# A change to a kernel

A Trainium2 kernel in raw Bass. Each change is traced through the code before it is run; then its result is given, and at the end why.

## The inputs

From the reference program:

~~~python
D_MODEL = 1024
BATCH = 1
SEQ = 256
DEPTH = 4
N_MIXERS = 3
HEAD_DIM = 64
PLE_DIM = 256
D_FF = 4 * D_MODEL
NORM_EPS = 1e-6
NEG_INF = -1e30
Q_BLOCK = 128
REL_BUCKETS = 32
REL_MAX_DIST = 128
REL_HEADS = D_MODEL // HEAD_DIM
DA_HEADS = D_MODEL // (2 * HEAD_DIM)
DA_IN = 3 * D_MODEL
NSA_HEADS = D_MODEL // HEAD_DIM
NSA_KV_GROUPS = 4
NSA_GROUP_SIZE = NSA_HEADS // NSA_KV_GROUPS
NSA_CMP_LEN = 32
NSA_CMP_STRIDE = 16
NSA_CMP_HIDDEN = 256
NSA_SEL_LEN = 64
NSA_TOP_N = 16
NSA_WINDOW = 512
NSA_Q_CHUNK = 64
NSA_FORCE_SCORE = 1e4
NSA_KV_DIM = NSA_KV_GROUPS * HEAD_DIM
NSA_IN = NSA_HEADS * HEAD_DIM + 6 * NSA_KV_DIM + 3 * NSA_HEADS
FOX_HEADS = D_MODEL // HEAD_DIM
FOX_IN = 3 * D_MODEL + FOX_HEADS
N_DA = (DEPTH + 2) // 3
N_NSA = (DEPTH + 1) // 3
N_FOX = DEPTH // 3
DEPTH_2 = 2
D_FF_2 = 2816
SSD_EXPAND = 2
SSD_D_INNER = SSD_EXPAND * D_MODEL
SSD_HEAD_DIM = 64
SSD_HEADS = SSD_D_INNER // SSD_HEAD_DIM
SSD_GROUPS = 4
SSD_HPG = SSD_HEADS // SSD_GROUPS
def setup_inputs(seed=0):
    out = dict(first_inputs(seed))
    for name, value in second_inputs(seed + 1).items():
        if name != "x":
            out[name + "_2"] = value
    return out
def setup_inputs(seed=0):
    import zlib
    import numpy as np
    out = dict(_drawn_inputs(seed))
    spreads = {}
    factors = {'da_subln': 2.905,
     'ln_ffn1_2': 8.0,
     'ln_mix_2': 7.162,
     'conv_b_2': 30.361,
     'd_skip_2': 28.112,
     'ssd_norm_2': 39.371,
     'q_lora_norm_2': 8.0,
     'kv_lora_norm_2': 8.0,
     'q_norm_2': 8.0,
     'k_norm_2': 8.0,
     'ln_ffn2_2': 8.0}
    for name, (base, spread) in spreads.items():
        noise = np.random.default_rng([zlib.crc32(name.encode()), seed]).standard_normal(out[name].shape)
        drawn = base * np.exp(spread * noise) if base else spread * noise
        out[name] = __import__('jax').numpy.asarray(drawn.astype(out[name].dtype))
    for name, factor in factors.items():
        out[name] = (out[name] * factor).astype(out[name].dtype)
    return out
~~~

## The kernel

This version passes the check below. Parts that the changes do not touch are left out, as marked.

~~~python
import math
from contextlib import ExitStack, contextmanager
import numpy as np
import concourse.bass as bass
from concourse import mybir
from concourse.alu_op_type import AluOpType as ALU
F32 = mybir.dt.float32
F32R = mybir.dt.float32r
I32 = mybir.dt.int32
ACT = mybir.ActivationFunctionType
AX = mybir.AxisListType
P = 128
D = 1024
S = 256
# ... lines 15 to 23 left out
NCMP = (S - 32) // 16 + 1
# ... lines 25 to 32 left out
        self.eng, self.n, self.per, self.i, self.last = eng, {}, {}, None, None
# ... lines 34 to 36 left out
        self.last = s
# ... lines 38 to 64 left out
def shape_constants():
# ... lines 66 to 83 left out
    cend = np.arange(NCMP)[None, None, :] * 16 + 31
    cmask = np.zeros((P, NT, 16), np.float32)
    cmask[:, :, :NCMP] = (t >= cend)
# ... lines 87 to 111 left out
def build(nc, d, out, stop=None):
    ctx = ExitStack()
    with ctx:
        sb = lambda n, s, dt=F32: ctx.enter_context(nc.sbuf_tensor(n, s, dt))
        sem = lambda n: ctx.enter_context(nc.semaphore(n))
# ... lines 117 to 123 left out
        ar = sb("ar", [P, 14336])
# ... lines 125 to 150 left out
        s_d = sem("s_d")
# ... lines 152 to 183 left out
        s_o = sem("s_o")
        s_od = sem("s_od")
# ... lines 186 to 220 left out
        s_yd = sem("s_yd")
        s_yk = sem("s_yk")
        s_ywa = sem("s_ywa")
        s_ywd = sem("s_ywd")
        s_qa = sem("s_qa")
        s_sr = sem("s_sr")
        s_kc = sem("s_kc")
        s_qc = sem("s_qc")
        s_tri = sem("s_tri")
        s_xr = sem("s_xr")
        s_xt = sem("s_xt")
        s_fr = sem("s_fr")
        s_km = sem("s_km")
        s_kd = sem("s_kd")
        s_ng = sem("s_ng")
        s_x0 = sem("s_x0")
        s_ga = sem("s_ga")
        s_gb = sem("s_gb")
        s_gur = sem("s_gur")
        s_gu = sem("s_gu")
        s_gz = sem("s_gz")
        s_gx = sem("s_gx")
        s_gg = sem("s_gg")
        s_cw = sem("s_cw")
        s_kv = sem("s_kv")
        s_cs = sem("s_cs")
        s_cm = sem("s_cm")
        s_cx = sem("s_cx")
        s_cp = sem("s_cp")
        s_ct = sem("s_ct")
        s_cc = sem("s_cc")
# ... lines 252 to 257 stand in the diff
            v = t[:, at:at + n]
            if len(shape) == 2:
                return v
            names = "abcd"[:len(shape) - 1]
            return v.rearrange(f"p ({' '.join(names)}) -> p {' '.join(names)}", **{c: s for c, s in zip(names[1:], shape[2:])})
        qk = view(ar, 0, [P, DC, 2, S])
        vv = view(ar, 4096, [P, NT, D])
        bias = view(ar, 6144, [P, H64, S])
        scb = view(ar, 10240, [P, 2, 2, 384])
        ptb = [view(ar, 11776, [P, 2, 384]), view(ar, 13568, [P, 2, 384])]
        otmp = view(ar, 12544, [P, 2, 2, P])
        orow = yT[:, :, :].rearrange("p c t -> p (c t)").rearrange("p (q n) -> p q n", q=NT)
        rr = view(ar, 13312, [P, 2, 2, S])
        hh = view(ar_r, 0, [P, 4, 2, S])
        hl = view(ar_r, 2048, [P, 4, 2, S])
        sq = view(ar, 0, [P, DC, S])
        tn = view(ar, 2048, [P, DC, S])
        sg = view(ar, 2048, [P, DC, S])
        pT = view(ar_r, 0, [P, 2, S])
        pTl = view(ar_r, 2048, [P, 2, S])
        prow = view(ar, 4096, [P, NT, S])
        std, r2 = view(sm, 608, [P, 2]), view(sm, 610, [P, 2])
        bank = lambda b: ps[:, b, :].rearrange("p (g t) -> p g t", g=2)
        def wv(t, slot, cols, kc):
            return t[:, slot, 0:kc * cols].rearrange("p (k n) -> p k n", n=cols)
        sizes = []
        landed = []
        read = {}
        def load(E, parts, size):
            n = E.m
            E.m += 1
            slot = n % NS
# ... lines 290 to 299 left out
        def sp_wide(E, w, cols, kc=DC):
# ... lines 301 to 317 left out
        def sp_glu(E, w13, w2, between=None):
# ... lines 319 to 323 left out
            for u in range(n):
# ... lines 325 to 327 left out
                if u == 4 and between is not None:
                    between(E)
# ... lines 330 to 359 left out
        def pe_T(E, xa, xb, b0, s, cols=S, kc=DC, k0=0, first=True, final=True, width=S, between=None):
            n, a, b = pe_block(E, cols, kc)
            nm = cols // P
            for m in range(nm):
# ... lines 364 to 371 left out
                if between is not None:
                    between(m)
# ... lines 374 to 382 left out
        def pe_wide(E, b0, s, between=None):
            n, a, b = pe_block(E, S, DC)
            for m in range(2):
# ... lines 386 to 393 left out
                if between is not None and m == 0:
                    between()
# ... lines 396 to 404 left out
        def pe_pair(E, b0, s, after=None, xa=ah, xb=al, first=True, final=True, s2=None):
# ... lines 406 to 418 left out
        def pe_rows(E, xa, xb, out, s, cols=512, kcs=(4, 4)):
# ... lines 420 to 436 left out
        def pe_sums(E, pair, pairs, b, at=0):
# ... lines 438 to 463 left out
        def act_square(E, pair, src, s=s_sq):
# ... lines 465 to 480 left out
        def act_normed(E, nch, b, oh, mid=0, hi=0):
# ... lines 482 to 489 left out
        def dve_normed(E, src, gcol, nch, b, oh, ol, mid=0, lo=0):
# ... lines 491 to 505 left out
        def act_scaled(E, gcol, squares=True, his=(), chunks=range(DC), freed=False):
# ... lines 507 to 527 left out
        def act_rows_post(E, gcol, squares, ahead):
            for _ in range(ahead):
# ... lines 530 to 549 left out
        def dve_rows_post(E, post, gcol, ahead):
            for _ in range(ahead):
# ... lines 552 to 577 left out
        def pe_rows_turned(E, held=0):
# ... lines 579 to 586 left out
        def pe_outs(E, late):
            for u in range(4):
                E.eng.wait_ge(s_ol, E.next(s_ol, 2))
                blk, a, b = pe_block(E, D, 2)
                for q in range(NT):
                    if u == 0 and q == 1:
                        E.eng.wait_ge(s_od, E.sofar(s_od))
# ... lines 594 to 607 left out
        def pe_down(E, u, n, s, after=None):
# ... lines 609 to 634 left out
        def pe_mlp(E):
            back, hs0 = E.n.get(s_hr, 0), E.n.get(s_hs, 0)
            def h(u, between=None):
# ... lines 638 to 641 left out
                pe_wide(E, 2 - 2 * (u % 2), s_md, between)
# ... lines 643 to 792 left out
        def pe_glu(E, s_up, final=False):
            base, tgs, hs0 = E.n.get(s_hr, 0), E.n.get(s_tg, 0), E.n.get(s_hs, 0)
            def h(u, between=None):
                if u >= 2:
                    E.eng.wait_ge(s_hs, hs0 + 2 * u - 3)
                pe_wide(E, 2, s_md, between)
# ... lines 799 to 835 left out
        def act_glu(E, final=False):
# ... lines 837 to 895 left out
        def dve_added(E, scale, gcol=None, los=(0, 0, 0, 1), s=s_x, ready=s_md, b0=4):
# ... lines 897 to 919 left out
        def pe_strip(E, kind, b, m, blk, s=s_mm):
# ... lines 921 to 923 left out
            for k in range(DC):
                if kind == "v":
# ... lines 926 to 930 left out
        def act_strip(E, kind, i, b, rooted="k", hi=True):
            if kind in rooted:
                E.skip(s_kd)
            else:
                E.eng.wait_ge(s_mm, E.next(s_mm))
                if kind == "v":
# ... lines 937 to 944 left out
        def dve_strip(E, kind, i, b):
            E.eng.wait_ge(s_km, E.next(s_km))
            nc.vector.tensor_tensor(qk[:, 2 * i:2 * i + 2, "qk".index(kind), :], bank(b), stb, ALU.mult).then_inc(s_kd, E.adds(s_kd))
# ... lines 948 to 961 left out
        def pe_attention_strips(E, score, value, wide, evicted, scd, rooted="k", tail=None):
            n, e, pc, od = 8, *(E.n.get(s, 0) for s in (s_e, s_pc, s_od))
# ... lines 964 to 972 left out
            def values(j):
                E.eng.wait_ge(s_pc, pc + j + 1)
                if j == n - 1:
                    E.eng.wait_ge(s_od, od + j - 1)
                elif j and j < n - 2:
                    E.eng.wait_ge(s_od, od + j)
                if j % 2 == 0:
                    E.eng.wait_ge(*evicted["v", j // 2])
                for c in range(2):
                    o = ps[:, 7 if j == n - 2 else 6, c * S:(c + 1) * S]
                    nc.tensor.matmul(o[:, 0:wide], ptb[j % 2][:, c, 0:P], value(j, c, 0), start=True, stop=True)
                    nc.tensor.matmul(o[:, P:P + wide], ptb[j % 2][:, c, P:2 * P], value(j, c, 0), start=True, stop=False)
                    mm = nc.tensor.matmul(o[:, P:P + wide], ptb[j % 2][:, c, 2 * P:], value(j, c, 1), start=False, stop=True)
# ... lines 986 to 993 left out
            for j in range(n):
# ... lines 995 to 1004 left out
                if j + 2 >= n and tail is not None:
                    tail(j + 2 - n, od)
# ... lines 1007 to 1012 left out
            for s in (s_e, s_pc, s_od):
# ... lines 1014 to 1017 left out
        def act_attention(E, n, squares=False, strips=None, rooted="k", deep=16, tail=None, middle=None, first=None):
# ... lines 1019 to 1027 left out
                nc.scalar.activation(ptb[j % 2][:, :, :], ps[:, 4:6, 0:384], ACT.Copy).then_inc(s_pc, E.adds(s_pc))
            def square(j):
                E.eng.wait_ge(s_od, E.next(s_od))
                if E.seen(s_hn, 1):
                    E.eng.wait_ge(s_hn, E.sofar(s_hn, 1))
                for q in range(NT):
                    act = nc.scalar.activation(osq[:, j % 2, q, :], o4[:, q, j, :], ACT.Square, accum_out=hs[:, 8 * q + j:8 * q + j + 1])
                act.then_inc(s_hn, E.adds(s_hn))
            exps(0)
            if first is not None:
                first()
            for j in range(n):
                if j < deep:
                    probs(j)
                if j + 1 < n:
                    exps(j + 1)
                if j + 2 >= n and tail is not None:
                    tail(j + 2 - n)
                if j >= deep:
                    probs(j)
                if callable(strips):
                    strips(j)
                else:
                    for kind, i in AHEAD[j]:
                        act_strip(E, kind, i, 7, rooted)
                if squares and j >= 2 and j + 3 != n:
                    square(j - 2)
                if squares and j + 4 == n:
                    square(j - 1)
                    middle()
            if squares:
                square(n - 2)
# ... lines 1060 to 1066 stand in the diff
                if j >= 2:
                    E.eng.wait_ge(s_pt, pt + j - 1)
                for q, (a, b) in enumerate(COLS):
                    w = b - a
                    scale = 0.125 if kind == "fox" else r8[:, q:q + 1]
                    tab = bias[:, 2 * (j % 8):2 * (j % 8) + 2, S - w:] if table else mask[:, S - w:].unsqueeze(1).to_broadcast([P, 2, w])
                    op = nc.vector.scalar_tensor_tensor(out=scb[:, j % 2, :, a:b], in0=ps[:, 2 * (j % 2):2 * (j % 2) + 2, a:b], scalar=scale, in1=tab,
                                                        op0=ALU.mult, op1=ALU.add)
                op.then_inc(s_scd, E.adds(s_scd))
                E.eng.wait_ge(s_scd, E.sofar(s_scd))
                for q, (a, b) in enumerate(COLS):
                    op = nc.vector.tensor_reduce(nm[:, j % 2, :, q], scb[:, j % 2, :, a:b], AX.X, ALU.max, negate=True)
                op.then_inc(s_mx, E.adds(s_mx))
            def out(j):
                r = rs[:, j % 2]
                E.eng.wait_ge(s_e, E.next(s_e))
                nc.vector.reciprocal(r, sums[:, j % 4]).then_inc(s_d, E.adds(s_d))
                E.eng.wait_ge(s_d, E.sofar(s_d))
                if kind == "da":
                    nc.vector.tensor_scalar(r[:, 1, :], r[:, 1, :], lamn[:, lamL[0]:lamL[0] + 1], None, ALU.mult).then_inc(s_d, E.adds(s_d))
                    E.eng.wait_ge(s_d, E.sofar(s_d))
                if kind == "nsa":
                    nc.vector.tensor_tensor(r, r, g6[:, :, j % 8, :, 1 + j // 8].rearrange("p q c -> p c q"), ALU.mult).then_inc(s_d, E.adds(s_d))
                    E.eng.wait_ge(s_d, E.sofar(s_d))
                E.eng.wait_ge(s_o, E.next(s_o))
                src = ps[:, 7 if strips is None and j == n - 2 else 6, :].rearrange("p (c q n) -> p c q n", c=2, q=NT)[:, :, :, 0:wide]
                rb = r.unsqueeze(3).to_broadcast([P, 2, NT, wide])
                if wide == P:
                    dst = orow.rearrange("p q (j c n) -> p c q j n", c=2, n=P)[:, :, :, j % 4, :]
                else:
                    dst = orow.rearrange("p q (j c n) -> p c q j n", c=2, n=64)[:, :, :, j % 8, :]
                if kind == "da":
                    nc.vector.tensor_tensor(otmp[:, :, :, :], src, rb, ALU.mult).then_inc(s_d, E.adds(s_d))
                    E.eng.wait_ge(s_d, E.sofar(s_d))
                    nc.vector.tensor_tensor(o4[:, :, j, :], otmp[:, 0], otmp[:, 1], ALU.add).then_inc(s_od, E.adds(s_od))
                elif kind == "nsa" and j >= 8:
                    t = otn
                    nc.vector.tensor_tensor(t, src, rb, ALU.mult).then_inc(s_d, E.adds(s_d))
                    E.eng.wait_ge(s_d, E.sofar(s_d))
                    nc.vector.tensor_tensor(dst, dst, t, ALU.add).then_inc(s_od, E.adds(s_od))
                else:
                    nc.vector.tensor_tensor(dst, src, rb, ALU.mult).then_inc(s_od, E.adds(s_od))
            if kind == "fox":
                dve_strip(E, "q", 1, 7)
            scaled(0)
            if strips is None:
                dve_lo(E)
            for j in range(n):
                if kind == "fox" and j:
                    for of, i in AHEAD[j - 1]:
                        if of == "q":
# ... lines 1118 to 1126 stand in the diff
                    if j + 1 == deep:
                        scaled(j + 2)
                else:
                    if j + 3 == n:
                        if middle is not None:
                            middle()
                        scaled(n - 1)
                    lows = len(AHEAD[j - 1] if j else FIRST[3:])
                    for _ in range(min(lows, 1)):
                        dve_lo(E)
                    for of, i in AHEAD[j]:
                        if of == "k":
                            dve_strip(E, of, i, 7)
                    for _ in range(lows - 1):
                        dve_lo(E)
            if tail is not None:
                tail()
            out(n - 1)
            E.skip(s_pt, n)
        def pe_scores_heads(keys_of, fox=False):
            def score(j, c, qs, keys, o):
                lo = slice(64 * c, 64 * c + 64)
                if fox:
                    nc.tensor.matmul(o, fsel[lo, j, :], fcl[lo, keys], start=True, stop=False)
                return nc.tensor.matmul(o, qk[lo, j % 8, 0, qs], keys_of(j)[lo, keys], start=not fox, stop=True)
            return score
        def pe_turn_bank(E, b, src):
            for c in (2 * b, 2 * b + 1):
                for q in range(NT):
                    o = ps[:, b, (c % 2) * S + q * P:(c % 2) * S + (q + 1) * P]
                    last = nc.tensor.transpose(o, src[:, q, c * P:(c + 1) * P], ident[:, :])
            last.then_inc(s_tp, E.adds(s_tp))
        def pe_turn_tail(E):
            def tail(i, od):
                E.eng.wait_ge(s_od, od + 4 + 2 * i)
# ... lines 1162 to 1165 left out
            return tail, late
        def act_turn(E, scale=1.0, oh=None, banks=range(4)):
# ... lines 1168 to 1174 left out
        def dve_turn(E, scale=1.0, oh=None, ol=None, banks=range(4)):
# ... lines 1176 to 1322 left out
        def sp_qkv(E, w, between=None, narrow=None):
            for n, (kind, i) in enumerate(FIRST + LATER):
                at = 1024 * "qkv".index(kind) + S * i
                sp_cols(E, w[:, at:at + S], S, DC)
                if n == 1:
                    if between is not None:
                        between(E)
                    if narrow is not None:
                        sp_cols(E, narrow, 16, 8)
        def pe_first(E, b, s=s_mm):
# ... lines 1333 to 1344 left out
        def pe_da(E, layer):
# ... lines 1346 to 1373 left out
            pe_attention_strips(E, score, lambda j, c, t: v4[:, t, j, :], P, evicted, scd, tail=lambda i, od: turned((i,)))
            E.skip(s_mixa, 2)
            return lambda: turned((2, 3))
        def act_da(E, layer):
            gain = lambda c: subl[:, layer // 3:layer // 3 + 1]
            def middle():
# ... lines 1380 to 1392 left out
            act_attention(E, 8, True, tail=lambda i: act_turn(E, gain, banks=(i,)), middle=middle, first=lambda: act_hi(E))
# ... lines 1394 to 1401 left out
        def dve_subln(E, half):
# ... lines 1403 to 1406 left out
            E.eng.wait_ge(s_od, E.sofar(s_od))
# ... lines 1408 to 1435 left out
        def pe_fox(E):
# ... lines 1437 to 1450 left out
            tail, late = pe_turn_tail(E)
            pe_scores(E, score, 0, scd)
            pe_attention_strips(E, score, lambda j, c, t: v4[:, t, j, 64 * c:64 * c + 64], 64, evicted, scd, "qk", tail)
# ... lines 1454 to 1460 left out
        def act_fox(E):
# ... lines 1462 to 1468 left out
            act_attention(E, 8, False, None, "qk", tail=lambda i: act_turn(E, banks=(i,)))
            act_turn(E, banks=(2, 3))
        def dve_fox(E):
# ... lines 1472 to 1484 left out
            E.eng.wait_ge(s_km, E.next(s_km))
            nc.vector.tensor_tensor(fx[h, :], ps[h, 2, 0:S], st[h, :], ALU.mult).then_inc(s_d, E.adds(s_d))
            E.eng.wait_ge(s_d, E.sofar(s_d))
            nc.vector.tensor_scalar(fx[h, :], fx[h, :], bfc[h, :], None, ALU.add).then_inc(s_d, E.adds(s_d))
            E.eng.wait_ge(s_d, E.sofar(s_d))
            nc.vector.tensor_scalar(fm[h, :], fx[h, :], 0.0, None, ALU.min).then_inc(s_d, E.adds(s_d))
            nc.vector.scalar_tensor_tensor(out=fn[h, :], in0=fx[h, :], scalar=-1.0, in1=fx[h, :], op0=ALU.mult, op1=ALU.min).then_inc(s_mix, E.adds(s_mix))
            dve_lo(E)
            E.eng.wait_ge(s_mixa, E.next(s_mixa))
            nc.vector.tensor_tensor(fm[h, :], fm[h, :], fn[h, :], ALU.subtract).then_inc(s_d, E.adds(s_d))
            E.eng.wait_ge(E.last, E.sofar(E.last))
            nc.vector.tensor_tensor_scan(fc[h, :], onesw[h, :], fm[h, :], 0.0, ALU.mult, ALU.add).then_inc(s_d, E.adds(s_d))
            E.eng.wait_ge(E.last, E.sofar(E.last))
            nc.vector.tensor_scalar(fc[h, :], fc[h, :], -8.0, None, ALU.mult).then_inc(s_d, E.adds(s_d))
            E.eng.wait_ge(E.last, E.sofar(E.last))
            for at in (0, 64):
                nc.vector.tensor_copy(fcl[at:at + H64, :], fc[h, :]).then_inc(s_d, E.adds(s_d))
            E.eng.wait_ge(E.last, E.sofar(E.last))
            for at in (32, 96):
                last = nc.vector.tensor_tensor(fcl[at:at + H64, :], fc[h, :], fcl[h, :].bitcast(F32), ALU.subtract)
            last.then_inc(s_go, E.adds(s_go))
            dve_lo(E)
            dve_attention(E, 8, "fox", False, 64, tail=lambda: dve_turn(E, banks=(0, 1)))
            dve_turn(E, banks=(2, 3))
        qn = lambda c: qk[:, c, 0, :]
        vsel = view(ar, 4096, [P, NT, DC, 64])
        vwin = view(ar, 5120, [P, NT, DC, 64])
        gat = [view(ar, at, [P, 16, 60]) for at in (10240, 11200)]
        otn = view(ar, 12544, [P, 2, NT, 64])
        gur = [view(ar, 5840, [P, S]), view(ar, 13280, [P, S])]
        gu, gz, ge = (view(ar, 5120 + 240 * k, [P, 2, 2, 60]) for k in range(3))
        pc = qk.rearrange("p (g v) a t -> p g v a t", v=2)[:, :, 0, 1, :].rearrange("p s (h n) -> p s h n", n=32)
        pcT = view(ar, 12800, [P, 4, P])
        vbd = view(ar, 4096, [P, 4, 4, 64])
        vcs = view(ar, 12544, [P, 4, 64])
        kcT = view(ar, 13312, [P, 2, 60])
        cmx, csm = view(ar, 13504, [P, 4, 8]), view(ar, 13536, [P, 4, 8])
        yf = yT[:, :, :].rearrange("p c t -> p (c t)")
        NSA_EV = ("q0", "ksel", "gates", "vsel", "c0", "c1", "q1", "q2", "q3", "kwin", "vwin")
        nsa_ev = {}
        gah, gal = [view(ar_r, 2048 * v, [P, 16, 60]) for v in range(2)], [view(ar_r, 2048 * v + 1024, [P, 16, 60]) for v in range(2)]
        blocks = ps[:, 7, :].rearrange("p (q h n) -> p q h n", q=NT, h=H64)
        def sp_nsa(E):
            w = d["nsa_w_in"][0]
            E.eng.wait_ge(s_x, 8)
            strip = lambda at: sp_cols(E, w[:, at:at + S], S, DC)
            strip(1024)
            strip(1280)
            strip(0)
            strip(1536)
            sp_cols(E, w[:, 2560:2608], 48, 8)
            strip(1792)
            for n in range(2):
                sp_wide(E, d["nsa_cmp_w1"][0, n], 256, 16)
            for i in range(1, 4):
                strip(S * i)
            strip(2048)
            strip(2304)
            sp_downs(E, d["nsa_w_out"][0])
        def pe_nsa(E):
            for name in NSA_EV:
                nsa_ev[name] = E.next(s_ev)
            scd, e, pcs, od = (E.n.get(s, 0) for s in (s_scd, s_e, s_pc, s_od))
            score = pe_scores_heads(lambda j: qk[:, 2 * (j % 8 // 2) + j // 8, 1, :])
            value = lambda j, c, t: (vsel if j < 8 else vwin)[:, t, j % 8, :]
            def evicted(name):
                E.eng.wait_ge(s_ev, nsa_ev[name])
            def hidden(n, b0):
                for h in range(2):
# ... lines 1554 to 1562 left out
            def compressed():
# ... lines 1564 to 1566 left out
                for g in range(4):
                    for k in range(2):
                        last = nc.tensor.matmul(ps[0:NCMP, 7, S + 64 * g:S + 64 * g + 64], ge[:, 1, k, g::4], cw2v[:, k, :], start=k == 0, stop=k == 1, skip_group_check=True)
                last.then_inc(s_cw, 1)
            def block_scores():
                for q in range(NT):
                    for j in range(8):
                        last = nc.tensor.matmul(blocks[:, q, 2 * j:2 * j + 2, 0:NCMP], qn(j)[:, q * P:(q + 1) * P], kcT[:, :, j // 2::4], start=True, stop=True)
# ... lines 1575 to 1580 left out
            def block_values(half):
                for g in (2 * half, 2 * half + 1):
                    last = nc.tensor.matmul(ps[:, 7, (g % 2) * S:(g % 2) * S + S], pcT[:, g, :], vbd[:, g, :, :].rearrange("p h n -> p (h n)"), start=True, stop=True)
# ... lines 1584 to 1592 left out
            def values(j):
                E.eng.wait_ge(s_pc, pcs + j + 1)
                if j:
                    E.eng.wait_ge(s_od, od + j)
# ... lines 1597 to 1621 left out
            for j in range(16):
                if j in (1, 3, 5, 7):
                    evicted({1: "q1", 3: "q2", 5: "q3", 7: "kwin"}[j])
                if j < 8:
                    pe_scores(E, score, j + 1, scd)
                if 7 <= j < 14:
                    pe_scores(E, score, j + 2, scd)
                if j in (0, 2, 4, 5, 6):
                    if j == 4:
                        E.eng.wait_ge(s_kv, 1)
                    elif j:
                        evicted({2: "q1", 5: "q3", 6: "kwin"}[j])
                    blk = pe_block(E, S, DC)
                    pe_strip(E, "v" if j == 6 else "q", 7, 0, blk)
                elif j == 3:
                    evicted("q2")
                    E.eng.wait_ge(s_gg, 1)
                    compressed()
                elif j == 7:
                    evicted("vwin")
                    block_scores()
                turn(j)
                if j in (0, 2, 4, 5, 6):
                    pe_strip(E, "v" if j == 6 else "q", 7, 1, blk, s_km if j == 5 else s_mm)
                elif j == 15:
                    E.eng.wait_ge(s_ca, 3)
                    for b in range(2):
                        pe_turn_bank(E, b, orow)
                if j == 0:
                    evicted("vsel")
                elif j == 9:
                    evicted("vwin")
                if j < 8:
                    values(j)
                elif j > 8:
                    values(j - 1)
                if j == 10:
                    E.eng.wait_ge(s_cp, 1)
                    block_turned(0)
                elif j == 11:
                    E.eng.wait_ge(s_cc, 1)
                    E.eng.wait_ge(s_vb, 1)
                    block_values(0)
                elif j == 12:
                    E.eng.wait_ge(s_ca, 1)
                    block_values(1)
                elif j == 13:
                    E.eng.wait_ge(s_ca, 2)
                    block_turned(1)
                elif j == 14:
                    E.eng.wait_ge(s_cc, 2)
                    block_values(0)
                elif j == 15:
                    block_values(1)
            values(15)
            E.skip(s_kd, 3)
            for s in (s_e, s_pc, s_od, s_scd):
                E.skip(s, 16)
            E.eng.wait_ge(s_ca, 4)
            def late():
                for b in range(2, 4):
                    pe_turn_bank(E, b, orow)
            return late
        def act_keys(E, v, b):
            for gp in range(2):
                src = ps[64 * gp:64 * gp + 64, b, :].rearrange("p (g t) -> p g t", g=2)
                for half in (slice(0, 64), slice(64, P)):
                    dst = qk[half].rearrange("p (g r v) a t -> p g r v a t", r=2, v=2)[:, :, gp, v, 1, :]
                    last = nc.scalar.activation(dst, src, ACT.Copy)
            last.then_inc(s_ev, E.adds(s_ev))
        def act_values(E, dst, b):
            for q in range(NT):
                for r in range(2):
                    last = nc.scalar.activation(dst[:, q].rearrange("p (g r) n -> p g r n", r=2)[:, :, r, :],
                                                bank(b)[:, q, :].rearrange("p (g n) -> p g n", g=4), ACT.Copy, scale=r2[:, q:q + 1])
            last.then_inc(s_ev, E.adds(s_ev))
        def gathered(v, half, gp, b):
            dst = gat[v].rearrange("p (b a) (n g r) -> p b a n g r", b=2, g=2, r=2)
            return dst[64 * half:64 * half + 64, b, :, :, :, gp].rearrange("p a n g -> p g n a")
        def act_nsa(E):
# ... lines 1702 to 1705 left out
            for gp in range(2):
                src = ps[64 * gp:64 * gp + 64, 0, :].rearrange("p (g n a t) -> p g n a t", g=2, a=8, t=2)
                for half in range(2):
                    for b in range(2):
                        last = nc.scalar.activation(gathered(0, half, gp, b), src[:, :, b:b + NCMP, :, half], ACT.Copy)
# ... lines 1711 to 1727 left out
            E.eng.wait_ge(s_mm, E.next(s_mm))
            act_values(E, vsel, 6)
            act_hi(E)
            act_hi(E)
            for n in range(2):
                E.eng.wait_ge(s_mm, E.next(s_mm))
                nc.scalar.activation(gur[n][0:60, :], ps[0:60, 7 - 4 * n, 0:S], ACT.Copy).then_inc(s_ev, E.adds(s_ev))
                if n == 0:
                    act_hi(E)
            E.eng.wait_ge(s_gur, 1)
            nc.scalar.activation(gu, ps[:, 5, 0:240].rearrange("p (v m n) -> p v m n", v=2, m=2), ACT.Copy).then_inc(s_gu, 1)
            def between(j):
                if j in (0, 2, 4):
                    i = j // 2 + 1
                    E.eng.wait_ge(s_mm, E.next(s_mm))
                    nc.scalar.activation(qk[:, 2 * i:2 * i + 2, 0, :], bank(7), ACT.Copy).then_inc(s_ev, E.adds(s_ev))
                elif j == 1:
                    E.eng.wait_ge(s_gz, 1)
                    nc.scalar.activation(ge, gz, ACT.Exp, scale=-2.0 * math.sqrt(2.0 / math.pi)).then_inc(s_gx, 1)
                elif j == 5:
                    E.eng.wait_ge(s_kd, E.next(s_kd))
                    act_keys(E, 1, 7)
                elif j == 6:
                    E.eng.wait_ge(s_mm, E.next(s_mm))
                    act_values(E, vwin, 7)
                elif j == 9:
                    E.eng.wait_ge(s_cm, 1)
                    nc.scalar.activation(pc[:, :, :, 0:NCMP], pc[:, :, :, 0:NCMP], ACT.Exp).then_inc(s_cx, 1)
                elif j in (10, 13):
                    E.eng.wait_ge(s_ct, {10: 1, 13: 2}[j])
                    nc.scalar.activation(pcT, ps[:, 7, :].rearrange("p (g n) -> p g n", g=4), ACT.Copy).then_inc(s_cc, 1)
                if j < 7:
# ... lines 1760 to 1765 stand in the diff
        def dve_nsa(E):
            dve_rstd(E)
            dve_score_root(E)
            nc.vector.tensor_scalar(nr2, r2, -1.0, None, ALU.mult).then_inc(s_ng, E.adds(s_ng))
            dve_lo(E)
            dve_spread(E, 3)
            dve_rooted(E, 0)
            E.eng.wait_ge(s_km, E.next(s_km))
            for gp in range(2):
                src = ps[64 * gp:64 * gp + 64, 1, :].rearrange("p (g n a t) -> p g n a t", g=2, a=8, t=2)
                root = st[64 * gp:64 * gp + 64, :].rearrange("p (n a t) -> p n a t", a=8, t=2)
                for half in range(2):
                    for b in range(2):
                        last = nc.vector.tensor_tensor(gathered(1, half, gp, b), src[:, :, b:b + NCMP, :, half],
                                                       root[:, b:b + NCMP, :, half].unsqueeze(1).to_broadcast([64, 2, NCMP, 8]), ALU.mult)
            last.then_inc(s_d, E.adds(s_d))
            dve_lo(E)
            E.eng.wait_ge(s_d, E.sofar(s_d))
            E.eng.wait_ge(s_ga, 1)
            for v in range(2):
                at = G2["nsa_cmp_pe"] + 16 * v
                nc.vector.tensor_tensor(gat[v], gat[v], g2[:, at:at + 16].unsqueeze(2).to_broadcast([P, 16, 60]), ALU.add).then_inc(s_gb, E.adds(s_gb))
            for v in range(2):
                E.eng.wait_ge(s_uh, E.next(s_uh))
                nc.vector.tensor_tensor(gal[v], gat[v], gah[v].bitcast(F32), ALU.subtract).then_inc(s_op, E.adds(s_op))
            dve_rooted(E, 5)
            for _ in range(2):
                dve_lo(E)
            E.eng.wait_ge(s_ev, nsa_ev["gates"])
            nc.vector.tensor_scalar(gates[:, :, :], gates[:, :, :], 1.0, None, ALU.add).then_inc(s_d, E.adds(s_d))
            E.eng.wait_ge(s_d, E.sofar(s_d))
            nc.vector.reciprocal(gates[:, :, :], gates[:, :, :]).then_inc(s_d, E.adds(s_d))
            for _ in range(4):
                dve_lo(E)
            p15 = pc[:, :, :, 0:NCMP]
            def step(op, *args, **kw):
                op(*args, **kw).then_inc(s_d, E.adds(s_d))
                E.eng.wait_ge(s_d, E.sofar(s_d))
            def added(i):
                o = orow[:, i // 2, 512 * (i % 2):512 * (i % 2) + 512]
                E.eng.wait_ge(s_od, E.sofar(s_od))
                E.eng.wait_ge(s_cv, i + 1)
                nc.vector.tensor_tensor(o, o, ps[:, 7, :], ALU.add).then_inc(s_ca, 1)
                E.eng.wait_ge(s_ca, i + 1)
            def between(j):
                if j == 0:
                    E.eng.wait_ge(s_gu, 1)
                    step(nc.vector.tensor_tensor, gz, gu, gu, ALU.mult)
                    step(nc.vector.tensor_scalar, gz, gz, 0.044715, 1.0, ALU.mult, ALU.add)
                    nc.vector.tensor_tensor(gz, gz, gu, ALU.mult).then_inc(s_gz, 1)
                elif j == 1:
                    E.eng.wait_ge(s_gx, 1)
                    step(nc.vector.tensor_scalar, ge, ge, 1.0, None, ALU.add)
                    step(nc.vector.reciprocal, ge, ge)
                    nc.vector.tensor_tensor(ge, ge, gu, ALU.mult).then_inc(s_gg, 1)
                elif j == 3:
                    E.eng.wait_ge(s_cw, 1)
                    step(nc.vector.memset, kcT, 0.0)
                    for c in range(2):
                        half = slice(64 * c, 64 * c + 64)
                        nc.vector.tensor_copy(kcT[half, c, :], ps[half, 7, 0:60])
                    nc.vector.tensor_copy(vcs[0:NCMP], ps[0:NCMP, 7, S:].rearrange("p (g n) -> p g n", g=4)).then_inc(s_kv, 1)
                if 0 < j < 8:
                    dve_lo(E)
                if j == 5:
                    dve_rooted(E, 7)
                elif j == 7:
# ... lines 1833 to 1842 stand in the diff
                        last = nc.vector.scalar_tensor_tensor(out=pc[:, a, :, 0:n], in0=blocks[:, q, h, 0:n], scalar=r8[:, q:q + 1],
                                                              in1=bias[:, h, 159 - P * q::16], op0=ALU.mult, op1=ALU.add)
                    last.then_inc(s_d, E.adds(s_d))
                    E.eng.wait_ge(s_d, E.sofar(s_d))
                    step(nc.vector.tensor_reduce, cmx, p15, AX.X, ALU.max)
                    nc.vector.tensor_tensor(p15, p15, cmx.unsqueeze(3).to_broadcast([P, 4, 8, NCMP]), ALU.subtract).then_inc(s_cm, 1)
                elif j == 9:
                    E.eng.wait_ge(s_cx, 1)
                    step(nc.vector.tensor_reduce, csm, p15, AX.X, ALU.add)
                    step(nc.vector.reciprocal, csm, csm)
                    step(nc.vector.tensor_tensor, csm.rearrange("p (q b) h -> p q b h", q=NT), csm.rearrange("p (q b) h -> p q b h", q=NT),
                         gates.rearrange("p q (a h b) -> p q a h b", a=2, b=3)[:, :, :, :, 0], ALU.mult)
                    for q in range(NT):
                        x = pc[:, 2 * q:2 * q + 2, :, 0:NCMP]
                        last = nc.vector.tensor_tensor(x, x, cmaskv[:, q, 0:NCMP].unsqueeze(1).unsqueeze(1).to_broadcast([P, 2, 8, NCMP]), ALU.mult)
                    last.then_inc(s_d, E.adds(s_d))
                    E.eng.wait_ge(s_d, E.sofar(s_d))
# ... lines 1860 to 1866 stand in the diff
        cin = view(ar, 6144, [P, 2, 2, 260])
        cout = view(ar, 7184, [P, 4, 2, S])
        cex = view(ar, 9232, [P, 2, 2, S])
        ee = view(ar, 6144, [P, 2, 8, P])
        stt = view(ar, 8208, [P, 512])
        reach = view(ar, 10256, [P, P])
        sides = view(ar, 10384, [P, 24])
        crow = view(ar, 10416, [P, P])
        pick = view(ar, 10544, [P, P])
        mixt = view(ar, 11952, [P, S])
        brow2 = view(ar, 10800, [P, 4, P])
        rws = view(ar, 11312, [P, 4, 32])
        xdw = view(ar, 11440, [P, 8, 64])
        xdt = view(ar, 12288, [P, 2, 8, 64])
        zt = view(ar, 13312, [P, 2, 512])
        sqk, sqq = view(ar, 12288, [P, 2, S]), view(ar, 12800, [P, 4, S])
        rk = view(ar, 13824, [P, 2, S])
        am = view(ar_r, 0, [P, 2, 8, P])
        stq = view(ar_r, 2048, [P, 2, 2, P])
        dhi = view(ar_r, 2560, [P, S])
        cw = view(sm, 16, [P, 120])
        dtb, alog = view(sm, 136, [P, 1]), view(sm, 137, [P, 1])
        dsk = view(sm, 138, [P, 32])
        s16 = view(sm, 556, [P, 16])
        ssum, ssd2, nrm = view(sm, 574, [P, 2, 4]), view(sm, 582, [P, 2]), view(sm, 584, [P, 6])
        posi = sb("posi", [P, NT], I32)
        dx, dm, dn, acT, wsT, eaT = (yf[:, 256 * k:256 * k + 256] for k in range(6))
        cqT = yf[:, 0:1024].rearrange("p (c t) -> p c t", t=S)
        ckT = yf[:, 1024:1536].rearrange("p (c t) -> p c t", t=S)
        krT = yf[:, 1536:1792]
        krr = view(ar, 13312, [P, NT, 64])
        bh, bl = view(ar_r, 0, [P, DC, S]), view(ar_r, 2048, [P, DC, S])
# ... lines 1899 to 2434 left out
        def pe_mla(E, layer):
# ... lines 2436 to 2498 left out
            scd, e, pc, od, sg = (E.n.get(s, 0) for s in (s_scd, s_e, s_pc, s_od, s_sg))
# ... lines 2500 to 2513 left out
            def values(j):
                E.eng.wait_ge(s_pc, pc + j + 1)
                if j:
                    E.eng.wait_ge(s_od, od + j)
# ... lines 2518 to 2523 left out
            def gate(j, between=None):
                if j:
                    E.eng.wait_ge(s_sg, sg + j)
                pe_T(E, ah, al, 7, s_mm, between=between)
# ... lines 2528 to 2543 left out
            def banks(m):
                if m == 0:
                    E.eng.wait_ge(s_od, od + 3)
                    for b in range(3):
                        pe_turn_bank(E, b, orow)
            def last_bank(k):
                if k == 2:
                    E.eng.wait_ge(s_od, od + 4)
# ... lines 2552 to 2554 left out
            for s in (s_scd, s_e, s_pc, s_od, s_sg):
# ... lines 2556 to 2720 left out
        def dve_mla(E, layer, gcol):
# ... lines 2722 to 2763 left out
            def out(j):
                r = rs[:, j % 2]
                E.eng.wait_ge(s_e, E.next(s_e))
                nc.vector.reciprocal(r, sums[:, j % 3]).then_inc(s_d, E.adds(s_d))
                E.eng.wait_ge(s_d, E.sofar(s_d))
                E.eng.wait_ge(s_o, E.next(s_o))
                src = ps[:, 6, :].rearrange("p (c q n) -> p c q n", c=2, q=NT)
                dst = orow.rearrange("p q (j c n) -> p c q j n", c=2, n=P)[:, :, :, j, :]
                nc.vector.tensor_tensor(dst, src, r.unsqueeze(3).to_broadcast([P, 2, NT, P]), ALU.mult).then_inc(s_od, E.adds(s_od))
# ... lines 2773 to 2837 left out
            dve_glu(E)
            dve_rows(E)
            dve_added(E, 0.5, None, (0, 0, 0, 0), s_x, s_yt, 0)
            dve_normed(E, xT, gg("ln_mix_2", layer, 8), DC, 3, ah, al, lo=1)
            dve_ssd(E, layer)
            dve_mla(E, layer, gg("ln_ffn2_2", layer, 8))
            dve_glu(E)
            if layer + 1 < DEPTH2:
                dve_rows(E)
                dve_added(E, 0.5, gg("ln_ffn1_2", layer + 1, 8), (0, 0, 0, 1), s_x, s_yt, 0)
            else:
                dve_fin(E)
        block = ctx.enter_context(nc.Block())
        @block.sync
        def _(eng):
            E = Track(eng)
            sp_first(E)
            for layer in range(DEPTH):
                if layer % 3 == 0:
                    sp_qkv(E, d["da_w_in"][layer // 3], sp_consts if layer == 0 else None)
                    sp_downs(E, d["da_w_out"][layer // 3])
                elif layer == 1:
                    sp_nsa(E)
                else:
                    sp_fox(E)
                sp_rest(E, layer)
            for layer in range(DEPTH2):
                sp_second(E, layer)
            sp_fin(E)
        @block.gpsimd
        def _(eng):
            E = Track(eng)
# ... lines 2870 to 2875 stand in the diff
        @block.tensor
        def _(eng):
            E = Track(eng)
            pe_start(E)
            for layer in range(DEPTH):
                if layer % 3 == 0:
                    late = pe_da(E, layer)
                elif layer == 1:
                    late = pe_nsa(E)
                else:
                    late = pe_fox(E)
                pe_outs(E, late)
                pe_mlp(E)
                pe_ple(E)
            for layer in range(DEPTH2):
                pe_second(E, layer)
            if E.m != len(sizes):
                raise ValueError(f"{E.m} blocks used, {len(sizes)} loaded")
        @block.scalar
        def _(eng):
            E = Track(eng)
            act_first(E)
            act_start(E, g1(0, 0))
            act_lam(E)
            for layer in range(DEPTH):
                if layer % 3 == 0:
                    act_da(E, layer)
                    act_subln(E, 1)
                    act_turn(E, lambda c: subl[:, layer // 3:layer // 3 + 1], banks=(2, 3))
                elif layer == 1:
                    act_nsa(E)
                else:
# ... lines 2908 to 2917 left out
        def _(eng):
# ... lines 2919 to 2921 left out
            for layer in range(DEPTH):
                if layer % 3 == 0:
# ... lines 2924 to 2935 left out
                    dve_attention(E, 8, "da", True, P, tail=lambda: dve_turn(E, gain, banks=(0, 1)), middle=lambda: dve_subln(E, 0))
# ... lines 2937 to 2956 left out
def kernel(**inputs):
# ... lines 2958 to 2962 left out
    for name, a in {**given, **shape_constants()}.items():
        arrays[f"in_{name}"] = a
        d[name] = nc.dram_tensor(f"in_{name}", a.shape, mybir.dt.from_np(a.dtype), kind="ExternalInput").ap()
    out = nc.dram_tensor("out_0", (1, S, D), F32, kind="ExternalOutput").ap()
# ... lines 2967 to 2969 left out
~~~

## The check

Each version is built for the chip and then run in the instruction-level simulator with its race detector on. The run must end, and the outputs must be finite and agree with the reference within bounds. A version can fail by a data race, a semaphore race, a deadlock, NaN or inf, wrong values, a read of memory that it has not written, or a refusal by the build. The simulator fills memory that was never written with NaN and refuses most reads of bytes that still belong to an earlier tile. The race detector takes semaphore waits and drains, with what follows from them, as order. Queue order serves between TensorE's matmuls and transposes, except in the row-tile case below; on another engine it does not order a compute instruction's write after an earlier compute instruction's read, whatever the distance. It also counts as data races, when nothing orders them, two engines on one PSUM bank and 32-partition quadrant, reads included; two matmuls from different row tiles of one tiling mode into one bank and quadrant; and two Pool instructions in which different Q7 cores both read or both write the same 16 partitions, the cores being counted from each operand's start partition. A wait on an engine's compute instruction covers its earlier compute instructions. Most reads of SBUF or PSUM bytes last written under another tensor's name are refused, padding included.

## Change 1, to the kernel above

~~~diff
--- before.py
+++ after.py
@@ -252,6 +252,7 @@
         s_cv = sem("s_cv")
         s_vb = sem("s_vb")
         s_ca = sem("s_ca")
+        s_vz = sem("s_vz")
         scratch = nc.dram_tensor("bias_rows", [H64, 512], F32, kind="Internal").ap()
         def view(t, at, shape):
             n = math.prod(shape[1:])
@@ -1060,7 +1061,7 @@
                 square(n - 1)
             else:
                 E.skip(s_od, n)
-        def dve_attention(E, n, kind, table, wide=64, strips=None, deep=16, tail=None, middle=None):
+        def dve_attention(E, n, kind, table, wide=64, strips=None, deep=16, tail=None, middle=None, ahead=()):
             pt = E.n.get(s_pt, 0)
             def scaled(j):
                 E.eng.wait_ge(s_sc, E.next(s_sc))
@@ -1118,9 +1119,11 @@
                             dve_strip(E, of, i, 7)
                 if j < deep and j + 1 < n and (strips is not None or j + 2 < n):
                     scaled(j + 1)
+                if j in ahead:
+                    out(j - 1)
                 if j >= deep and j + 2 < n:
                     scaled(j + 2)
-                if j:
+                if j and j not in ahead:
                     out(j - 1)
                 if callable(strips):
                     strips(j)
@@ -1760,6 +1763,13 @@
                     act_hi(E)
             act_attention(E, 16, strips=between, deep=8)
             act_turn(E)
+        def pool_nsa(E):
+            E.eng.wait_ge(s_od, 16)
+            nc.gpsimd.memset(vbd, 0.0).then_inc(s_vz, 1)
+            E.eng.wait_ge(s_vz, 1)
+            for h in range(4):
+                last = nc.gpsimd.tensor_copy(vbd[32 * h:32 * h + NCMP, :, h, :], vcs[0:NCMP])
+            last.then_inc(s_vb, 1)
         def dve_rooted(E, b):
             E.eng.wait_ge(s_km, E.next(s_km))
             nc.vector.tensor_tensor(bank(b), bank(b), stb, ALU.mult).then_inc(s_kd, E.adds(s_kd))
@@ -1833,10 +1843,6 @@
                     nc.vector.memset(pc[:, :, :, NCMP:], 0.0)
                     nc.vector.memset(pc[:, 0:2, :, 7:NCMP], NEG)
                 elif j == 8:
-                    step(nc.vector.memset, vbd, 0.0)
-                    for h in range(4):
-                        last = nc.vector.tensor_copy(vbd[32 * h:32 * h + NCMP, :, h, :], vcs[0:NCMP])
-                    last.then_inc(s_vb, 1)
                     E.eng.wait_ge(s_cs, 1)
                     for a in range(4):
                         q, h, n = a // 2, slice(8 * (a % 2), 8 * (a % 2) + 8), (7, NCMP)[a // 2]
@@ -1860,7 +1866,7 @@
                     nc.vector.tensor_tensor(p15, p15, csm.unsqueeze(3).to_broadcast([P, 4, 8, NCMP]), ALU.mult).then_inc(s_cp, 1)
                 elif j in (11, 12, 14, 15):
                     added({11: 0, 12: 1, 14: 2, 15: 3}[j])
-            dve_attention(E, 16, "nsa", True, strips=between, deep=8)
+            dve_attention(E, 16, "nsa", True, strips=between, deep=8, ahead=(9, 10))
             dve_turn(E)
         xs = view(ar, 0, [P, NT, 4, 512])
         bct = view(ar, 4096, [P, 2, 4, S])
@@ -2870,6 +2876,8 @@
             pool_start(E)
             for layer in range(DEPTH):
                 pool_added(E)
+                if layer == 1:
+                    pool_nsa(E)
                 pool_added(E)
             for _ in range(2 * DEPTH2):
                 pool_added(E)
~~~

### Trace

1. Hunks in order.
 - Hunk 1 adds semaphore `s_vz`.
 - Hunk 2 adds `ahead=()` to `dve_attention`.
 - Hunk 3 moves `out(j - 1)` in front of `scaled(j + 2)` for j in `ahead`. It touches `otn`, `orow`, `rs` and PSUM bank 6.
 - Hunk 4 adds `pool_nsa`: a wait on `s_od` 16, a memset of `vbd`, `s_vz`, then four copies `vcs` -> `vbd`, and `s_vb`.
 - Hunk 5 removes the same memset and copies from VectorE's `between(8)`.
 - Hunk 6 passes `ahead=(9, 10)` for the NSA layer.
 - Hunk 7 calls `pool_nsa` in layer 1, between two `pool_added`.

2. Addresses of the moved operands, in fp32 columns of `ar`. `vbd = view(ar, 4096, [P, 4, 4, 64])` is 4096..5119. `vsel = view(ar, 4096, [P, NT, DC, 64])` is 2*8*64 = 1024 columns, also 4096..5119. `vcs = view(ar, 12544, [P, 4, 64])` is 12544..12799. `otn = view(ar, 12544, [P, 2, NT, 64])` is 2*2*64 = 256 columns, also 12544..12799. So `vbd` lies on `vsel`, and `vcs` lies exactly on `otn`. All are views of one tensor `ar`, so the name rule raises nothing.

3. Value of `s_od` at the Pool wait. Layer 0 is "da": the only printed increment in its `out(j)` is on `o4`, eight times. ACT's `square` also takes eight `E.next(s_od)`. NSA adds one per `out(j)`. The value 16 is therefore reached by the completion of `out(7)` of NSA, at VectorE's j=8 (8 is not in `ahead`). The wait names the intended point.

4. Is `vsel` still being read when Pool clears `vbd`? Its last reader is `values(7)`, since `value` picks `vsel` only for j < 8. `out(7)` waits `s_o` for that matmul before it reads bank 6, and the increment to 16 follows. The TensorE read is ordered before the memset. Closed by `E.eng.wait_ge(s_o, E.next(s_o))`.

5. Is `vcs` written before the Pool copies? VectorE writes `vcs[0:NCMP]` in `between(3)` with `.then_inc(s_kv, 1)`. The instruction that carries `s_od` to 16 is later on VectorE, and a wait on it covers earlier ones. Closed.

6. Legality on Pool: all operands are in SBUF, so the ban on PSUM for GpSimd does not bite. The copies read partitions 0..14 and write 32h..32h+14. The Trainium skill's GPSIMD page warns that consecutive Pool instructions are not a barrier between cores. The memset covers 128 partitions and the copies overwrite part of it from operands counted from another start. `E.eng.wait_ge(s_vz, 1)` stands between, which orders them. The four copies write disjoint partitions, and all read from the same start, so the core counting agrees among them.

7. Consumer of `vbd`: TensorE at j=11 does `E.eng.wait_ge(s_vb, 1)` before `block_values(0)`. The increment is on the last of four copies and the wait covers the earlier ones. `s_vb` gets one increment in total, now from Pool. Closed.

8. Does reordering in hunk 3 hang? At j=7 VectorE runs `scaled(8)`, then, by `if j + 1 == deep: scaled(j + 2)`, `scaled(9)`; j=8 runs `scaled(10)`. At j=9, `out(8)` now comes before `scaled(11)`. It needs `values(8)`, which TensorE issues at its j=9 after `pe_scores(11)`. Those scores reuse the bank pair of score 9, already consumed by `scaled(9)`. `values(8)` needs `s_od` od+8, given by `out(7)`, and `probs(8)`, which ACT issues after `exps(9)`; that uses `scaled(9)`. At j=10, `out(9)` needs `pe_scores(12)` (after `scaled(10)`, done) and `probs(9)`, after `exps(10)`, also served by `scaled(10)`. No cycle in the printed lines.

9. Hunk 5 removes VectorE's reads of `vcs`. Which order went with them? Formerly VectorE read `vcs` in `between(8)` and itself wrote `otn` later in `out(8)`, with `s_d` waits between on the same queue (for example `E.eng.wait_ge(s_d, E.sofar(s_d))` in `between(8)`). Now the reader is Pool and the writer VectorE, so a semaphore path from the Pool copies to `out(8)` is needed.

10. Where is that path? `out(8)` takes the branch `elif kind == "nsa" and j >= 8`, with `t = otn` and `nc.vector.tensor_tensor(t, src, rb, ALU.mult)`. Before this VectorE waits on `s_e` (ACT), `s_d` (own) and `s_o` (TensorE). The `s_o` increment comes from `values(8)`, at TensorE's j=9. TensorE's printed wait on `s_vb` is at j=11, after `values(10)` has been issued at that j. So `values(8)` and `values(9)` precede any learning of Pool's progress. ACT's `between(8)` does nothing printed and `between(9)` waits `s_cm`, from VectorE. `between(8)` on VectorE waits only `s_cs`, from TensorE's `block_scores` at j=7, and its own `s_d`.

11. Could timing alone settle it? Pool starts once `out(7)` is done, clears 1024 columns, waits, then reads `vcs` four times. VectorE in that time runs `between(8)` and reaches `out(8)`, which `ahead` makes earlier than before. A finish in time would still not count, since between two engines the detector takes only waits and drains, with what follows from them, as order. So `otn` written by VectorE against `vcs` read by Pool, partitions 0..14, columns 12544..12799, is an unordered write after read, in `out(8)` and again in `out(9)`. If the write lands first, the copies take wrong numbers into `vbd`. The body of `values` is partly left out; a wait on `s_vb` there would be a second one beside the printed j=11 wait, and nothing printed suggests it.

12. Placement in hunk 7. `pool_nsa` follows layer 1's first `pool_added`, whose body is left out. If that call needed the NSA layer's own output, Pool would block, `s_vb` would never come and TensorE would stop at j=11. If it serves something earlier, Pool arrives in time. The printed lines do not settle this, so it stays a possible deadlock that would pre-empt the race, since Pool would never issue its copies.

13. Weighing. The `vbd`/`vsel` overlay is closed by `s_od` 16, the Pool core rule by `s_vz`, and TensorE's read by `s_vb`. The `vcs`/`otn` overlay is left without any edge from Pool to VectorE before `out(8)`, on every schedule in which Pool reaches its copies. The deadlock depends on an unseen body and ranks second. The forecast is a data race reported on the shared columns 12544..12799 of `ar`.

Verdict before the run: it fails with a data race (chance of passing: 6 in 100).

### Result

The version failed with a data race.

~~~text
RaceCondition: Single-core race (core 0)
WRITE(ar) without proper synchronization with prior op READ(ar) which is Pool instruction #24, but this WRITE is only synchronized with Pool instructions through #19.
Prior Instruction I-1527 :  PL TensorCopy out=[dt.float32@ar_set+1380544:[[14336, 15], [256, 4], [1, 64]]] in=[dt.float32@ar_set+12544:[[14336, 15], [1, 256]]]  update:S[s_vb]++1
Current Instruction I-25409 : DVE TensorTensor wait:S[s_o]>=17 out=[dt.float32@ar_set+12544:[[14336, 128], [1, 256]]] in=[dt.float32@ps_set+3072:[[4096, 128], [128, 4], [1, 64]], dt.float32@sm_set+640:[[652, 128], [1, 4], [0, 64]]] op=AluOpType.mult  update:S[s_d]++1
~~~

## Trying a fix

Steps 9 to 11 found this. Pool #24, offset 1380544, is the h = 3 copy with `s_vb`, reading `vcs` at 12544; I-25409, `s_o` 17, is `out(8)` writing `otn`. VectorE must learn of `s_vb` first; ending `between(8)` with that wait keeps Pool's work and `ahead`.

~~~diff
--- before.py
+++ after.py
@@ -1853,4 +1853,5 @@
                     step(nc.vector.tensor_reduce, cmx, p15, AX.X, ALU.max)
                     nc.vector.tensor_tensor(p15, p15, cmx.unsqueeze(3).to_broadcast([P, 4, 8, NCMP]), ALU.subtract).then_inc(s_cm, 1)
+                    E.eng.wait_ge(s_vb, 1)
                 elif j == 9:
                     E.eng.wait_ge(s_cx, 1)
~~~

The wait comes after `out(7)` has raised `s_od` to 16, which Pool needs, and before `out(8)` and `out(9)` write `otn`. `s_vb` has one increment, on the last copy, so all four are covered, and no count changes. A cycle would need Pool's first layer-1 `pool_added` to depend on later NSA output, but the message lists the copy as prior. A race hidden elsewhere behind the reordered `out` calls remains the smaller risk. Chance of passing: 88 in 100.

The patched version passed the check.

The run confirms the edge: with `s_vb` awaited at the end of `between(8)`, no race or deadlock is reported; the patched version was not run on a chip. The patch cures the fault and keeps the copies on Pool and `ahead`. It gives up overlap of Pool's copies with the reciprocal and gate product of `out(8)`, which do not touch `vcs`; a wait directly before the first product into `otn` would keep that overlap.

## Why change 1 failed

The check decides it: only semaphore waits and drains, with what follows from them, order a write on one engine after a read on another. Before the change VectorE did both accesses, and the `s_d` waits in `between(8)` separated them.

A chip would be exposed too: the Trainium skill's architecture page calls unsynchronised concurrent access to the same memory a real hazard. Whether bytes would actually be overwritten in time was not run.

The trace in hindsight. Steps 9 and 10 decided it, and they hold. Step 11's list can be extended: `out(10)` was open as well, since `values(10)` is issued before TensorE's `s_vb` wait at j = 11; `out(11)` was covered through the `s_cv` wait in `added(0)`, if the increment, which stands in left-out lines, follows `block_values(0)`. The wait in the patched version stands before all of them.

Step 12's doubt, that the first `pool_added` might block Pool, is settled: Pool reached its last copy, and the patched version ran to its end. Step 11 left part of the body of `values` unseen, and the message shows that no `s_vb` wait before `values(8)` hides there.

To carry over. When a read of scratch columns moves to another engine, list every view over those columns and check that each later writer waits on something that follows the new reader.
